# Final layer norm and output store of the second token half split at column 768, with a matching column order in the last expert-combine tail

A Trainium2 kernel in raw Bass, reviewed for correctness before it was run.

## The reference

~~~python
import math
import jax, jax.numpy as jnp
from jax import lax
import numpy as np
D_MODEL = 1024
BATCH = 1
SEQ = 256
DEPTH = 2
CHUNK = 64
N_MIXERS = 2
N_CONV_LAYERS = (DEPTH + 1) // 2
N_MLA_LAYERS = DEPTH // 2
CONV_WIDTH = 31
MLA_HEADS = 8
MLA_NOPE = 128
MLA_ROPE = 64
MLA_V = 128
MLA_Q_RANK = 384
MLA_KV_RANK = 256
ROPE_THETA = 10000.0
Q_BLOCK = 128
PEER_HEADS = 8
PEER_N_KEYS = 128
PEER_N_EXPERTS = PEER_N_KEYS * PEER_N_KEYS
PEER_D_QUERY = 256
PEER_TOPK = 16
PEER_TOKEN_BLOCK = 128
LN_EPS = 1e-5
RMS_EPS = 1e-6
DEEPNORM_ALPHA = (2 * DEPTH) ** 0.25
DEEPNORM_BETA = (8 * DEPTH) ** -0.25
kernel_name = 'hybrid_conv_mla_peer_deepnorm'
def layer_norm(x, g, b):
    xf = x.astype(jnp.float32)
    mu = jnp.mean(xf, axis=-1, keepdims=True)
    var = jnp.mean(jnp.square(xf - mu), axis=-1, keepdims=True)
    y = (xf - mu) * lax.rsqrt(var + LN_EPS)
    return (y * g.astype(jnp.float32) + b.astype(jnp.float32)).astype(x.dtype)
def rms_norm(x, g):
    xf = x.astype(jnp.float32)
    y = xf * lax.rsqrt(jnp.mean(jnp.square(xf), axis=-1, keepdims=True) + RMS_EPS)
    return (y * g.astype(jnp.float32)).astype(x.dtype)
def rope_tables(positions):
    inv = 1.0 / (ROPE_THETA ** (jnp.arange(0, MLA_ROPE, 2, dtype=jnp.float32) / MLA_ROPE))
    ang = positions.astype(jnp.float32)[..., None] * inv
    return jnp.cos(ang), jnp.sin(ang)
def rotary(t, cos, sin):
    half = t.shape[-1] // 2
    t1, t2 = t[..., :half], t[..., half:]
    cos = cos.astype(t.dtype)
    sin = sin.astype(t.dtype)
    return jnp.concatenate([t1 * cos - t2 * sin, t2 * cos + t1 * sin], axis=-1)
def conv_module(x, w_in, b_in, w_dw, b_dw, ln_g, ln_b, w_out, b_out):
    h = x @ w_in + b_in
    a, gate = jnp.split(h, 2, axis=-1)
    h = a * jax.nn.sigmoid(gate)
    h = lax.conv_general_dilated(
        h, w_dw[:, None, :], window_strides=(1,), padding=[(CONV_WIDTH - 1, 0)],
        dimension_numbers=('NWC', 'WIO', 'NWC'), feature_group_count=D_MODEL) + b_dw
    h = jax.nn.silu(layer_norm(h, ln_g, ln_b))
    return h @ w_out + b_out
def mla_mixer(x, cos, sin, w_in, q_norm, kv_norm, w_uq, w_uk, w_uv, w_out):
    B, S, _ = x.shape
    c = x @ w_in
    c_q = rms_norm(c[..., :MLA_Q_RANK], q_norm)
    c_kv = rms_norm(c[..., MLA_Q_RANK:MLA_Q_RANK + MLA_KV_RANK], kv_norm)
    k_rope = rotary(c[..., MLA_Q_RANK + MLA_KV_RANK:], cos, sin)
    q = (c_q @ w_uq).reshape(B, S, MLA_HEADS, MLA_NOPE + MLA_ROPE)
    q_nope = q[..., :MLA_NOPE]
    q_rope = rotary(q[..., MLA_NOPE:], cos[:, :, None, :], sin[:, :, None, :])
    k_nope = (c_kv @ w_uk).reshape(B, S, MLA_HEADS, MLA_NOPE)
    v = (c_kv @ w_uv).reshape(B, S, MLA_HEADS, MLA_V)
    scale = (MLA_NOPE + MLA_ROPE) ** -0.5
    nb = S // Q_BLOCK
    key_chunk = jnp.arange(S) // CHUNK
    def to_blocks(t):
        return t.reshape(B, nb, Q_BLOCK, *t.shape[2:]).swapaxes(0, 1)
    def attend(args):
        qn, qr, start = args
        s = (jnp.einsum('bqhd,bkhd->bhqk', qn, k_nope)
             + jnp.einsum('bqhr,bkr->bhqk', qr, k_rope)).astype(jnp.float32) * scale
        q_chunk = (start + jnp.arange(Q_BLOCK)) // CHUNK
        mask = key_chunk[None, :] <= q_chunk[:, None]
        s = jnp.where(mask, s, jnp.finfo(jnp.float32).min)
        p = jax.nn.softmax(s, axis=-1).astype(v.dtype)
        return jnp.einsum('bhqk,bkhd->bqhd', p, v)
    starts = jnp.arange(nb, dtype=jnp.int32) * Q_BLOCK
    o = lax.map(attend, (to_blocks(q_nope), to_blocks(q_rope), starts))
    o = o.swapaxes(0, 1).reshape(B, S, MLA_HEADS * MLA_V)
    return o @ w_out
def peer(x, w_q, sub_keys, u, v):
    B, S, D = x.shape
    T = B * S
    xt = x.reshape(T, D)
    q = (xt @ w_q).reshape(T, PEER_HEADS, 2, PEER_D_QUERY // 2)
    s = jnp.einsum('thpd,pnd->thpn', q, sub_keys).astype(jnp.float32)
    sv, si = lax.top_k(s, PEER_TOPK)
    cand = sv[:, :, 0, :, None] + sv[:, :, 1, None, :]
    cv, ci = lax.top_k(cand.reshape(T, PEER_HEADS, PEER_TOPK * PEER_TOPK), PEER_TOPK)
    i1 = jnp.take_along_axis(si[:, :, 0, :], ci // PEER_TOPK, axis=-1)
    i2 = jnp.take_along_axis(si[:, :, 1, :], ci % PEER_TOPK, axis=-1)
    experts = (i1 * PEER_N_KEYS + i2).reshape(T, PEER_HEADS * PEER_TOPK)
    gates = jax.nn.softmax(cv, axis=-1).reshape(T, PEER_HEADS * PEER_TOPK).astype(x.dtype)
    nb = T // PEER_TOKEN_BLOCK
    def expert_block(args):
        xb, eb, gb = args
        ub = jnp.take(u, eb, axis=0)
        a = jax.nn.gelu(jnp.einsum('td,tkd->tk', xb, ub), approximate=False) * gb
        vb = jnp.take(v, eb, axis=0)
        return jnp.einsum('tk,tkd->td', a, vb)
    y = lax.map(expert_block, (xt.reshape(nb, PEER_TOKEN_BLOCK, D),
                               experts.reshape(nb, PEER_TOKEN_BLOCK, -1),
                               gates.reshape(nb, PEER_TOKEN_BLOCK, -1)))
    return y.reshape(B, S, D)
def setup_inputs(seed: int = 0) -> dict:
    key = jax.random.key(seed)
    ks = jax.random.split(key, 32)
    f32 = jnp.float32
    D, L, Lc, Lm = D_MODEL, DEPTH, N_CONV_LAYERS, N_MLA_LAYERS
    nrm = lambda k, shape, s: jax.random.normal(k, shape, f32) * s
    gain = lambda k, shape: 1.0 + 0.02 * jax.random.normal(k, shape, f32)
    x = jax.random.normal(ks[0], (BATCH, SEQ, D), f32)
    offsets = jax.random.randint(ks[1], (BATCH, 1), 0, 4096, dtype=jnp.int32)
    positions = offsets + jnp.arange(SEQ, dtype=jnp.int32)[None, :]
    return {
        'x': x,
        'positions': positions,
        'conv_w_in': nrm(ks[2], (Lc, D, 2 * D), D ** -0.5),
        'conv_b_in': nrm(ks[3], (Lc, 2 * D), 0.02),
        'conv_w_dw': nrm(ks[4], (Lc, CONV_WIDTH, D), CONV_WIDTH ** -0.5),
        'conv_b_dw': nrm(ks[5], (Lc, D), 0.02),
        'conv_ln_g': gain(ks[6], (Lc, D)),
        'conv_ln_b': nrm(ks[7], (Lc, D), 0.02),
        'conv_w_out': nrm(ks[8], (Lc, D, D), D ** -0.5 * DEEPNORM_BETA),
        'conv_b_out': nrm(ks[9], (Lc, D), 0.02),
        'mla_w_in': nrm(ks[10], (Lm, D, MLA_Q_RANK + MLA_KV_RANK + MLA_ROPE), D ** -0.5),
        'mla_q_norm': gain(ks[11], (Lm, MLA_Q_RANK)),
        'mla_kv_norm': gain(ks[12], (Lm, MLA_KV_RANK)),
        'mla_w_uq': nrm(ks[13], (Lm, MLA_Q_RANK, MLA_HEADS * (MLA_NOPE + MLA_ROPE)), MLA_Q_RANK ** -0.5),
        'mla_w_uk': nrm(ks[14], (Lm, MLA_KV_RANK, MLA_HEADS * MLA_NOPE), MLA_KV_RANK ** -0.5),
        'mla_w_uv': nrm(ks[15], (Lm, MLA_KV_RANK, MLA_HEADS * MLA_V), MLA_KV_RANK ** -0.5 * DEEPNORM_BETA),
        'mla_w_out': nrm(ks[16], (Lm, MLA_HEADS * MLA_V, D), (MLA_HEADS * MLA_V) ** -0.5 * DEEPNORM_BETA),
        'peer_w_q': nrm(ks[17], (L, D, PEER_HEADS * PEER_D_QUERY), D ** -0.5),
        'peer_sub_keys': nrm(ks[18], (L, 2, PEER_N_KEYS, PEER_D_QUERY // 2), (PEER_D_QUERY // 2) ** -0.5),
        'peer_u': nrm(ks[19], (L, PEER_N_EXPERTS, D), D ** -0.5),
        'peer_v': nrm(ks[20], (L, PEER_N_EXPERTS, D), DEEPNORM_BETA),
        'ln1_g': gain(ks[21], (L, D)),
        'ln1_b': nrm(ks[22], (L, D), 0.02),
        'ln2_g': gain(ks[23], (L, D)),
        'ln2_b': nrm(ks[24], (L, D), 0.02),
    }
def reference(x, positions, conv_w_in, conv_b_in, conv_w_dw, conv_b_dw, conv_ln_g, conv_ln_b,
              conv_w_out, conv_b_out, mla_w_in, mla_q_norm, mla_kv_norm, mla_w_uq, mla_w_uk,
              mla_w_uv, mla_w_out, peer_w_q, peer_sub_keys, peer_u, peer_v,
              ln1_g, ln1_b, ln2_g, ln2_b):
    cos, sin = rope_tables(positions)
    for i in range(DEPTH):
        j = i // N_MIXERS
        if i % N_MIXERS == 0:
            mix = conv_module(x, conv_w_in[j], conv_b_in[j], conv_w_dw[j], conv_b_dw[j],
                              conv_ln_g[j], conv_ln_b[j], conv_w_out[j], conv_b_out[j])
        else:
            mix = mla_mixer(x, cos, sin, mla_w_in[j], mla_q_norm[j], mla_kv_norm[j],
                            mla_w_uq[j], mla_w_uk[j], mla_w_uv[j], mla_w_out[j])
        x = layer_norm(DEEPNORM_ALPHA * x + mix, ln1_g[i], ln1_b[i])
        ff = peer(x, peer_w_q[i], peer_sub_keys[i], peer_u[i], peer_v[i])
        x = layer_norm(DEEPNORM_ALPHA * x + ff, ln2_g[i], ln2_b[i])
    return x
_drawn_inputs = setup_inputs
def setup_inputs(seed=0):
    import zlib
    import numpy as np
    out = dict(_drawn_inputs(seed))
    spreads = {}
    factors = {'mla_q_norm': 8.0, 'mla_kv_norm': 8.0}
    for name, (base, spread) in spreads.items():
        noise = np.random.default_rng([zlib.crc32(name.encode()), seed]).standard_normal(out[name].shape)
        drawn = base * np.exp(spread * noise) if base else spread * noise
        out[name] = __import__('jax').numpy.asarray(drawn.astype(out[name].dtype))
    for name, factor in factors.items():
        out[name] = (out[name] * factor).astype(out[name].dtype)
    return out
~~~

## The kernel before

This version passed the check below.

Parts that the change does not touch are left out, as marked.

~~~python
from contextlib import ExitStack
import concourse.bass as bass
from concourse import mybir
F32 = mybir.dt.float32
F32R = mybir.dt.float32r
F16 = mybir.dt.float16
I32 = mybir.dt.int32
U32 = mybir.dt.uint32
ACT = mybir.ActivationFunctionType
ALU = mybir.AluOpType
AX = mybir.AxisListType
P = 128
D = 1024
T = 256
HALVES = T // P
KD = D // P
DEPTH = 2
ALPHA = float((2 * DEPTH) ** 0.25)
LN_EPS = 1e-5
RMS_EPS = 1e-6
TAPS = 31
PAD = TAPS - 1
ROW = PAD + T + 2
PE_CHUNKS = (5, 6)
POOL_CHUNK = 7
DIAG_LOADS = 4
DIAG_AT = (4, 7, 10, 13)
ROWS_AT, COPY_AT = 20, 20
LANES = ((0, 1), (2, 3))
SHARED, SHARED_TAPS = 4, 22
AHEAD = 12
GLU_AT = {28: 2, 42: 3, 56: 4, 70: 5, 84: 6, 98: 7}
PRODUCTS = 6
GROUPS = 4
WARM_START, WARM_X, WARM_NORM, WARM_SILU = 10, 4, 20, 7
PER_GROUP = KD // GROUPS
HEADS = 8
NOPE, ROPE = 128, 64
Q_RANK, KV_RANK = 384, 256
KQ, KKV = Q_RANK // P, KV_RANK // P
CHUNK = 64
SCALE = float((NOPE + ROPE) ** -0.5)
MASKED = -1e30
PH = 8
NKEYS = 128
TOPK = 16
HP = 2 * PH
LOWEST = -3.0e38
RING = 3
BANKS = 4
EARLY = 35
PAIRS = (NKEYS - 1 - EARLY) // 2
CHOSEN_AT = 33
EXP_AT = 24
PICK_LOWS = (27, 33)
TALL, WIDE = 4, 4
CANDS = TALL * TOPK + (TOPK - TALL) * WIDE
BATCH = 8
BATCHES = T // BATCH
DENSE = 8
PAIR_OF = [_b if _b < DENSE else DENSE + (_b - DENSE) * 3 // 2 for _b in range(BATCHES)]
BATCH_OF = {_pair: _b for _b, _pair in enumerate(PAIR_OF)}
GATE_SCALE = 2.0 ** 15
assert EARLY + 2 * PAIRS == NKEYS - 1 and PAIR_OF[-1] < PAIRS
OUT_HIGHS = (0, 1, 2, 3, 4, 5, 7, 8)
OUT_LAG, OUT_WHOLE, OUT_TURN = 2, 2, 3
ANGLES_AT = (16, 24, 32, 40)
TRIG_AT = 56
WEIGHTS_AT = (94, 100, 106)
STREAM = [("conv_in", 2 * KD), ("conv_out", KD), ("wq0", HP), ("u0", NKEYS), ("v0", NKEYS),
          ("mla_in", KQ + KKV + 1), ("mla_out", KD), ("wq1", HP), ("u1", NKEYS), ("v1", NKEYS)]
FIRST, BLOCKS = {}, {}
_g = 0
for _name, _n in STREAM:
    FIRST[_name], BLOCKS[_name] = _g, _n
    _g += _n
LEAD = {"wq0": 4, "mla_in": KQ + KKV + 1, "wq1": 4}
LEAD_COLS = 512
PROJECTED = {"wq0": KD}
PROJECTED["u0"] = PROJECTED["wq0"] + HP - LEAD["wq0"]
PROJECTED["wq1"] = PROJECTED["u0"] + NKEYS
PROJECTED["u1"] = PROJECTED["wq1"] + HP - LEAD["wq1"]
PARTS = 2
PART = KD // PARTS
X_PARTS = 4
X_PART = KD // X_PARTS
SPLITS_BEFORE = [X_PARTS + HALVES * GROUPS + HALVES * PARTS * _n for _n in range(2 * DEPTH - 1)]
C_BIN, C_BDW, C_LNG, C_LNB, C_TAPS = 0, 2 * KD, 3 * KD, 4 * KD, 5 * KD
CONV_COLS = 5 * KD + KD * TAPS
M_FREQ = KQ + KKV
MLA_COLS = KQ + KKV + 1
LN_ROWS = [3, 2, 2, 2]
TAIL = 8
TURN_AFTER = 2
GROW_FROM, GROW_EVERY = 63, 8
FAR = {}
def far(name, n, slot):
    FAR[FIRST[name] + n] = slot
for _n, _room in enumerate((91, 99, 107, 44, 52)):
    far("conv_out", RING + _n, _room)
for _n, _room in enumerate((64, 75, 83, 0)):
    far("wq0", _n, _room)
U_FAR, U_FAR_FROM = (40, 48, 56), 9
for _layer in range(DEPTH):
    for _i in range(U_FAR_FROM, EARLY):
        _k = (_i - U_FAR_FROM) % (len(U_FAR) + RING)
        if _k < len(U_FAR):
            far(f"u{_layer}", _i, U_FAR[_k])
V_FAR = (0, 8, 16, 24, 32, 40, 48, 56)
V_FAR_LATE = 64
for _layer in range(DEPTH):
    for _i in range(GROW_FROM, NKEYS + (LEAD["mla_in"] if _layer == 0 else 0)):
        _k = (_i - GROW_FROM) % (len(V_FAR) + RING + 1)
        if _k < len(V_FAR):
            far(f"v{_layer}", _i, V_FAR[_k])
        elif _k == len(V_FAR) + RING:
            far(f"v{_layer}", _i, V_FAR_LATE)
for _n, _room in enumerate((74, 82, 90, 12, 100)):
    far("mla_out", RING + _n, _room)
for _n, _room in enumerate((112, 120, 0, 20)):
    far("wq1", _n, _room)
OUT_LOWS_POOL = [FIRST["conv_out"] + _n for _n in (1, 2, 3, 4, 5, 7)]
USED_BEFORE = {}
_last = {}
for _c in range(_g):
    _home = ("far", FAR[_c]) if _c in FAR else _c % RING
    if _home in _last and (_c not in FAR or _last[_home] >= _c - 2 * (len(V_FAR) + RING + 1)):
        USED_BEFORE[_c] = _last[_home] + 1
    _last[_home] = _c
def last_high(c):
    n = c - FIRST["v0"] if c < FIRST["mla_in"] else c - FIRST["v1"]
    return min(_g - 1, c + RING + max(0, n - GROW_FROM + 1) // GROW_EVERY)
def last_high_u(n):
    if n < PICK_LOWS[0] - RING:
        return n + RING + min(n // 6, RING)
    return n + RING + (2 if n < 26 else 1 if n < 31 else 0)
def bank_of(n):
    return (n + RING) % BANKS
# ... lines 139 to 143 left out
def program(nc, x_rows, x_cols, positions, conv_par, diag, mla_par, ln_par, keys, w_uq, w_uk, w_uv,
            blocks, out):
    with ExitStack() as ctx:
        def sb(name, shape, dtype=F32):
            return ctx.enter_context(nc.sbuf_tensor(name, shape, dtype))
        def sem(name):
            return ctx.enter_context(nc.semaphore(name))
# ... lines 151 to 169 left out
        work = ctx.enter_context(nc.psum_tensor("work", [P, 4, 512], F32))
        y = ctx.enter_context(nc.psum_tensor("y", [P, 4, 512], F32))
# ... lines 172 to 322 left out
        def batches_before(layer):
            return layer * BATCHES
        def high_at(c):
            if c in FAR:
                return far_homes[:, FAR[c]:FAR[c] + 4, :].rearrange("p b t -> p (b t)")
            return high[:, c % RING, :]
        def low_at(c):
            if c in FAR:
                return far_homes[:, FAR[c] + 4:FAR[c] + 8, :].rearrange("p b t -> p (b t)")
# ... lines 332 to 346 left out
        def tap(k, w):
            at = C_TAPS + k * TAPS + w
            return conv_p[:, at:at + 1]
        def spread_gates(b):
            q = b % 2
# ... lines 352 to 356 left out
        def _(sp):
            def load(name, c):
                slot = c % RING
                src = blocks[name[:-1] if name[-1] in "01" else name]
                if name[-1] in "01":
                    src = src[int(name[-1])]
                sp.dma_start(raw[:, slot, :], src[c - FIRST[name]]).then_inc(landed[slot], 16)
            for part in range(X_PARTS):
                ks = slice(X_PART * part, X_PART * (part + 1))
                sp.dma_start(xT_in[:, ks, :], x_cols[:, ks, :]).then_inc(xT_in_ok[part], 16)
                if part < 2:
                    cols = slice(part * D // 2, (part + 1) * D // 2)
                    sp.dma_start(raw[:, 0, cols], blocks["conv_in"][0][:, cols]).then_inc(
                        (first_landed, landed[0])[part], 16)
            sp.wait_ge(first_landed, 16)
            for part, ready in ((0, second_landed), (1, landed[1])):
                cols = slice(part * D // 2, (part + 1) * D // 2)
                sp.dma_start(raw[:, 1, cols], blocks["conv_in"][1][:, cols]).then_inc(ready, 16)
            sp.wait_ge(landed[0], 16)
            load("conv_in", 2)
            sp.wait_ge(xT_in_ok[X_PARTS - 1], 16)
            sp.dma_start(conv_p, conv_par).then_inc(conv_par_in, 16)
            sp.wait_ge(first_low, 1)
            for name, _ in STREAM:
                for c in range(max(FIRST[name], RING), end_of[name]):
                    sp.wait_ge(high_made, c - RING + 1)
                    sp.wait_ge(low_made[c % RING], c // RING)
                    load(name, c)
            sp.wait_ge(x_ready[0], 2 * DEPTH)
            sp.dma_start(out[0], x[:, 0, :]).then_inc(out_ok, 16)
            for part in range(PARTS):
                cols = slice(part * D // PARTS, (part + 1) * D // PARTS)
                sp.wait_ge(x_ready[1], PARTS * (2 * DEPTH - 1) + part + 1)
                sp.dma_start(out[1][:, cols], x[:, 1, cols]).then_inc(out_ok, 16)
            sp.wait_ge(out_ok, 16 * (1 + PARTS))
        def make_low(eng, ops, c):
            slot = c % RING
            eng.wait_ge(high_made, c + 1)
            ops.tensor_tensor(low_at(c), raw[:, slot, :], high_at(c).bitcast(F32),
                              ALU.subtract).then_inc(low_made[slot], 1)
        @block.gpsimd
        def _(pool):
            def low_stage(a, b):
                for c in range(a, b):
                    make_low(pool, nc.gpsimd, c)
            nc.gpsimd.iota(iota, [[1, P]], base=0, channel_multiplier=0,
                           allow_small_or_imprecise_dtypes=True).then_inc(consts, 1)
            nc.gpsimd.memset(ident[:], 0.0).then_inc(pool_fill, 1)
            nc.gpsimd.memset(rms_eps, RMS_EPS)
            nc.gpsimd.memset(ones[:], 1.0).then_inc(consts, 1)
            nc.gpsimd.memset(padded[:, :, 0:PAD], 0.0).then_inc(consts, 1)
            pool.wait_ge(pool_fill, 1)
            nc.gpsimd.affine_select(out=ident[:], in_=ident[:], compare_op=ALU.not_equal, fill=1.0,
                                    base=0, pattern=[[-1, P]], channel_multiplier=1).then_inc(consts, 1)
            right = slice(D // 2, D)
            pool.wait_ge(high_made, 1)
            nc.gpsimd.tensor_tensor(low[:, 0, right], raw[:, 0, right], high[:, 0, right].bitcast(F32),
                                    ALU.subtract).then_inc(low_made[0], 1)
            low_stage(3, FIRST["conv_out"] + 1)
            for w in range(2, TAPS):
                pool.wait_ge(product_ok, w + 1)
                total, product = pool_sums[:, w % 2, :], products[:, w % PRODUCTS, :]
                if w >= 4:
                    pool.wait_ge(pool_step, w - 3)
                nc.gpsimd.tensor_tensor(total, products[:, w - 2, :] if w < 4 else total, product,
                                        ALU.add).then_inc(pool_step, 1)
            pool.wait_ge(pool_step, TAPS - 2)
            nc.gpsimd.tensor_tensor(conv[:, POOL_CHUNK, :], pool_sums[:, 0, :], pool_sums[:, 1, :],
                                    ALU.add).then_inc(pool_conv, 1)
            for c in OUT_LOWS_POOL:
                make_low(pool, nc.gpsimd, c)
            for layer in range(DEPTH):
                u0 = FIRST[f"u{layer}"]
                low_stage(u0 + RING, u0 + PICK_LOWS[0])
                if layer == 0:
                    pool.wait_ge(block_used, end_of["mla_in"])
                    nc.gpsimd.memset(mask, 0.0).then_inc(pool_fill, 1)
                    nc.gpsimd.memset(k_masked, 0.0).then_inc(consts, 1)
# ... lines 435 to 439 left out
        def _(pe):
            def wait_low(c):
                pe.wait_ge(low_made[c % RING], c // RING + 1)
            def project_merged(layer, pair):
                first = FIRST[f"u{layer}"]
                c0 = first + EARLY + 2 * pair
                for c in (c0, c0 + 1):
                    wait_low(c)
                    if c == c0:
                        pe.wait_ge(emptied, PROJECTED[f"u{layer}"] + c - first - 2)
                    bank = bank_of(c - first)
                    both = work[:, bank, :].rearrange("p (s t) -> p s t", s=2)
# ... lines 452 to 455 left out
                    for k in range(KD):
                        cols = slice(k * P, (k + 1) * P)
                        mm = nc.tensor.matmul(both[:, 0, :], w_low[:, cols], xT_high[:, k, :],
                                              start=False, stop=(k == KD - 1))
                    mm.then_inc(block_used, 1)
            def project_block(name, c, splits=None, release=False):
                first = FIRST[name]
                if c > 1:
                    wait_low(c)
                if name[0] == "u":
                    out_ = work[:, bank_of(c - first), 0:T]
                    if c == first + NKEYS - 1:
                        pe.wait_ge(emptied, PROJECTED[name] + c - first - 2)
                    elif c >= first + BANKS:
                        pe.wait_ge(emptied, c - BANKS + 1 - first + PROJECTED[name])
                elif name == "conv_in":
                    out_ = work[:, c % BANKS, 0:T]
                    if c >= BANKS:
                        chunk, gate = divmod(c - BANKS, 2)
                        pe.wait_ge(emptied if gate else glu_ok, chunk + 1)
                else:
                    out_ = work[:, c % RING, 0:T]
# ... lines 478 to 481 left out
                for k in range(KD):
# ... lines 483 to 495 left out
                    if release and k == RING - 1:
                        mm.then_inc(xT_free, 1)
                mm.then_inc(block_used, 1)
            def project(name, lo=0, hi=None, splits=None):
                first = FIRST[name]
                for c in range(first + lo, first + (hi or BLOCKS[name])):
                    project_block(name, c, splits if c == first else None)
            def lead(name, norm, h, blocks, width, out_, turn=False):
                rows = slice(h * P, (h + 1) * P)
                for m in blocks:
                    c = FIRST[name] + m
                    if h == 0:
                        wait_low(c)
                    w_high, w_low = high_at(c), low_at(c)
                    for n_in in range(D // width):
                        k = (m - blocks[0]) * (D // width) + n_in
                        if k % PART == 0:
                            wait_xT(SPLITS_BEFORE[norm] + PARTS * h + k // PART + 1)
                        cols = slice(n_in * width, (n_in + 1) * width)
                        for n, (a, w) in enumerate(((xT_high, w_high), (xT_high, w_low), (xT_low, w_high))):
                            mm = nc.tensor.matmul(out_, a[:, k, rows], w[:, cols],
                                                  start=(k == 0 and n == 0),
                                                  stop=(k == KD - 1 and n == 2))
                    if h == HALVES - 1:
                        mm.then_inc(block_used, 1)
                    if turn and m >= blocks[-1] - 1:
                        turn_part(norm, 1, m - blocks[-1] + 1)
                return mm
            def turn_rows(dst, src, n):
                for j in range(n):
                    cols = slice(j * P, (j + 1) * P)
                    mm = nc.tensor.transpose(dst[:, cols], src[:, cols], ident[:])
                return mm
            def combine_block(a_slot, c, start, stop, halves=range(HALVES), sides=range(2)):
                w_high, w_low = high_at(c), low_at(c)
                for h in halves:
                    rows = slice(h * P, (h + 1) * P)
                    for n, (a, v) in enumerate(((xT_high, w_high), (xT_high, w_low), (xT_low, w_high))):
                        for m in sides:
                            mm = nc.tensor.matmul(y[:, 2 * h + m, :], a[:, a_slot, rows],
                                                  v[:, m * 512:(m + 1) * 512],
                                                  start=(start and n == 0), stop=(stop and n == 2))
                if HALVES - 1 in halves and 1 in sides:
                    mm.then_inc(block_used, 1)
                return mm
            def combine_second_half(part, norm, blocks, turn_after, wait_block=None):
                for n in blocks:
                    if wait_block is not None:
                        wait_block(n)
                    mm = part(n, (1,), (0,))
                mm.then_inc(y_left, 1)
                for i, n in enumerate(blocks):
                    if i == turn_after and norm < 2 * DEPTH - 1:
                        turn_half(norm, 0)
                    part(n, (1,), (1,))
            def combine_tail(first, norm, wait_block, whole, wait_half=None):
                def part(n, halves, sides=range(2)):
                    return combine_block(n, first + n, whole and n == 0, n == TAIL - 1, halves, sides)
                for n in range(TAIL):
                    wait_block(first + n)
                    mm = part(n, (0,))
                mm.then_inc(y_half, 1)
                combine_second_half(part, norm, range(TAIL), TURN_AFTER, wait_half)
            def turn_part(n, h, part):
                if h == 1:
                    pe.wait_ge(x_ready[1], PARTS * n + part + 1)
                elif part == 0:
                    pe.wait_ge(x_ready[0], n + 1)
                for k in range(PART * part, PART * (part + 1)):
                    mm = nc.tensor.transpose(work[:, 2 * h + k // 4, (k % 4) * P:(k % 4 + 1) * P],
                                             x[:, h, k * P:(k + 1) * P], ident[:])
                mm.then_inc(x_turned, 1)
            def turn_half(n, h):
                for part in range(PARTS):
                    turn_part(n, h, part)
            def wait_xT(n):
                pe.wait_ge(xT_hi_ok, n)
                pe.wait_ge(xT_lo_ok, n)
            def keep_clock(n):
                for _ in range(n):
                    nc.tensor.matmul(y[:, 1, 0:P], ones[:], ones[:], start=True, stop=True)
            pe.wait_ge(consts, 2)
            keep_clock(WARM_START)
            project("conv_in", splits=1)
            pe.wait_ge(consts, 4)
            def to_rows(k):
                for h in range(HALVES):
                    mm = nc.tensor.transpose(row_bank(h, k), conv[:, k, h * P:(h + 1) * P], ident[:])
                return mm
            def to_columns(h, part):
                pe.wait_ge(norm_ok, PARTS * h + part + 1)
                for k in range(PART * part, PART * (part + 1)):
                    g, n = divmod(k, PER_GROUP)
                    mm = nc.tensor.transpose(group_bank(h, g)[:, n, :], rows_n[:, h, k * P:(k + 1) * P], ident[:])
                    if n == PER_GROUP - 1:
                        mm.then_inc(cols_mm, 1)
            for c, k in enumerate(PE_CHUNKS):
                pe.wait_ge(glu_ok, k + 1)
                pe.wait_ge(diag_in[c], 16 * DIAG_LOADS)
                for w in range(TAPS):
                    mm = nc.tensor.matmul(y[:, c, 0:T], diagonals[:, c, w * P:(w + 1) * P],
                                          padded[:, k, w:w + T], start=(w == 0), stop=(w == TAPS - 1))
                    if c == 1 and w == ROWS_AT:
                        pe.wait_ge(emptied, KD)
                        pe.wait_ge(glu_ok, KD)
# ... lines 601 to 628 left out
            for layer in range(DEPTH):
                if layer == 1:
# ... lines 631 to 703 left out
                    first = FIRST["mla_out"]
                    def out_part(k, halves, sides=range(2)):
                        return combine_block(k, first + k, k == 0, k == HEADS - 1, halves, sides)
                    def wait_head(k):
                        pe.wait_ge(att_h, k + 1)
                        pe.wait_ge(att_l, k + 1)
                        wait_low(first + k)
                    for h in range(HEADS):
                        att_out(h)
# ... lines 713 to 731 left out
                wq, norm = f"wq{layer}", 2 * layer
                lead(wq, norm, 0, range(LEAD[wq]), LEAD_COLS, y[:, 0, :], turn=True).then_inc(lead_mm, 1)
                lead(wq, norm, 1, range(LEAD[wq]), LEAD_COLS, y[:, 2, :])
                for h in range(HALVES):
# ... lines 736 to 786 left out
                def wait_both(c):
                    wait_low(c)
                    pe.wait_ge(a_low, c + 1 - first + NKEYS * layer)
                for c in range(first, end_of[v] - TAIL):
                    wait_both(c)
                    combine_block((c - first) % KD, c, c == first, False)
                combine_tail(end_of[v] - TAIL, 2 * layer + 1, wait_both, False)
        @block.scalar
        def _(act):
            A = nc.scalar.activation
# ... lines 797 to 799 left out
            def make_high(c):
# ... lines 801 to 804 left out
                if c in USED_BEFORE:
                    act.wait_ge(block_used, USED_BEFORE[c])
                A(high_at(c), raw[:, slot, :], ACT.Copy).then_inc(high_made, 1)
            def highs_to(c):
                for n in range(rounded[0], c + 1):
                    make_high(n)
            def project(name, empty, first=0):
                g0 = FIRST[name]
                for c in range(g0 + first, end_of[name]):
                    act.wait_ge(block_used, c + 1)
                    highs_to(c + RING)
                    empty(c - g0, work[:, c % RING, 0:T])
# ... lines 817 to 820 left out
            def std(n, h):
                if h == 0:
                    load_table(ACT.Sqrt, 0)
                act.wait_ge(var_ok, HALVES * n + h + 1)
                A(stats[:, 30 + h:31 + h], stats[:, 28 + h:29 + h], ACT.Sqrt).then_inc(std_ok, 1)
            def split_xT(n, h):
                for part in range(PARTS):
                    act.wait_ge(x_turned, PARTS * (HALVES * n + h) + part + 1)
                    A(xT_high[:, PART * part:PART * (part + 1), h * P:(h + 1) * P],
                      work[:, 2 * h + part, :].rearrange("p (k t) -> p k t", t=P),
# ... lines 831 to 844 left out
            def round_x(part):
                ks = slice(X_PART * part, X_PART * (part + 1))
                act.wait_ge(xT_in_ok[part], 16)
                A(xT_high[:, ks, :], xT_in[:, ks, :], ACT.Copy).then_inc(xT_hi_ok, 1)
            left, right = slice(0, D // 2), slice(D // 2, D)
            round_x(0)
# ... lines 851 to 866 left out
            def load_diagonals(n):
                c, part = divmod(n, DIAG_LOADS)
                edges = [(part + i) * TAPS // DIAG_LOADS * P for i in range(2)]
                act.dma_start(diagonals[:, c, edges[0]:edges[1]],
                              diag[:, c, edges[0]:edges[1]]).then_inc(diag_in[c], 16)
            for t in range(2 * KD):
                chunk, gate = divmod(t, 2)
                if t in DIAG_AT:
                    load_diagonals(DIAG_AT.index(t))
                act.wait_ge(block_used, t + 1)
                if gate:
                    bias = conv_p[:, C_BIN + KD + chunk:C_BIN + KD + chunk + 1]
# ... lines 879 to 892 left out
            for w in range(TAPS):
# ... lines 894 to 897 left out
                if w >= PRODUCTS:
                    act.wait_ge(pool_step, 1 if w == PRODUCTS else max(2, w - PRODUCTS - 1))
                bias = conv_p[:, C_BDW + POOL_CHUNK:C_BDW + POOL_CHUNK + 1] if w == 0 else 0.0
                A(products[:, w % PRODUCTS, :], padded[:, POOL_CHUNK, w:w + T], ACT.Identity,
# ... lines 902 to 909 left out
            def silu(h, g):
# ... lines 911 to 918 left out
                ks = slice(PER_GROUP * g, PER_GROUP * (g + 1))
                A(xT_high[:, ks, h * P:(h + 1) * P], group_bank(h, g), ACT.Copy).then_inc(xT_hi_ok, 1)
            for h in range(HALVES):
                for g in range(GROUPS):
# ... lines 923 to 926 left out
            for layer in range(DEPTH):
                if layer == 1:
# ... lines 929 to 943 left out
                    rms(0, 0, Q_RANK)
                    act.wait_ge(block_used, g0 + 4)
                    rms(0, 1, Q_RANK)
                    act.wait_ge(lead_mm, 3)
                    rms(1, 0, KV_RANK)
                    act.wait_ge(block_used, end_of["mla_in"])
                    rms(1, 1, KV_RANK)
                    highs_to(FIRST["mla_out"] + RING - 1)
# ... lines 952 to 990 left out
                for h in range(HALVES):
                    if h == 0:
                        act.wait_ge(lead_mm, (1, 4)[layer])
                    else:
                        act.wait_ge(block_used, full)
                    A(lead_rows[:, h, :], y[:, 2 * h, :], ACT.Copy).then_inc(lead_copied, 1)
                for h in range(HALVES):
# ... lines 998 to 1000 left out
                    if h == 0:
                        act.wait_ge(block_used, full + 1)
                        highs_to(full + RING)
                project(wq, lambda t, src: A(
                    queryT[:, t, :], src, ACT.Copy).then_inc(emptied, 1), LEAD[wq])
                u0 = FIRST[f"u{layer}"]
                act.wait_ge(block_used, u0 + 1)
                make_high(u0 + RING)
                for n in range(HALVES * HP // 4):
# ... lines 1010 to 1023 left out
                def split_after(c):
                    act.wait_ge(block_used, c + 1)
                    make_high(c + RING)
                v0 = FIRST[f"v{layer}"]
                def a_hi(c):
                    A(xT_high[:, (c - v0) % KD, :], big[:, c - v0, :], ACT.Copy).then_inc(a_high, 1)
                for n in range(EARLY):
                    if n == EXP_AT:
# ... lines 1032 to 1034 left out
                    if n + 1 < EARLY:
                        act.wait_ge(block_used, u0 + n + 2)
                        highs_to(u0 + last_high_u(n + 1))
                act.wait_ge(chosen_ok, layer + 1)
# ... lines 1039 to 1044 left out
                for pair in range(PAIRS):
                    n = u0 + EARLY + 2 * pair
                    act.wait_ge(block_used, n + 2)
                    copy_cross(pair)
                    if pair + 1 == PAIRS:
# ... lines 1050 to 1076 left out
                end = end_of[f"v{layer}"]
                for c in range(v0, end - TAIL):
                    if layer == 0 and c == v0 + TRIG_AT:
                        act.wait_ge(ang_ok, 1)
                        A(sinT[0:P // 2], angle[0:P // 2], ACT.Sin)
                        A(sinT[P // 2:P], angle[P // 2:P], ACT.Sin, scale=-1.0)
                        A(cosT, turns, ACT.Sin).then_inc(trig_ok, 1)
                    if layer == 0 and c - v0 in WEIGHTS_AT:
                        mla_weights(WEIGHTS_AT.index(c - v0))
                    act.wait_ge(block_used, c + 1)
                    a_hi(c + RING)
                    if c == end - TAIL - 1:
                        for late_block in range(end - TAIL + RING, end):
                            a_hi(late_block)
                    highs_to(last_high(c))
                highs_to(end - 1)
                if layer + 1 < DEPTH:
                    highs_to(FIRST["mla_in"] + 3)
                    norm_and_split(2 * layer + 1, end_of["mla_in"] - 1)
                    key_weights()
                else:
                    for h in range(HALVES):
                        std(2 * layer + 1, h)
        @block.vector
        def _(dve):
            V = nc.vector
            count = [0]
            def step(ins):
                count[0] += 1
                ins.then_inc(v_step, 1)
                dve.wait_ge(v_step, count[0])
            def step_before(ins):
                count[0] += 1
                ins.then_inc(v_step, 1)
                if count[0] > 1:
                    dve.wait_ge(v_step, count[0] - 1)
            def low_stage(a, b):
                for c in range(a, b):
                    make_low(dve, V, c)
            def layer_norm(n, h, end, bias_in=False, left=False):
                xs, ys = x[:, h, :], y[:, 2 * h:2 * h + 2, :].rearrange("p b n -> p (b n)")
                sides = [slice(m * D // 2, (m + 1) * D // 2) for m in range(2)]
                def add(cols):
                    if bias_in:
                        return V.tensor_tensor(xs[:, cols], xs[:, cols], ys[:, cols], ALU.add)
                    return V.scalar_tensor_tensor(xs[:, cols], xs[:, cols], ALPHA, ys[:, cols],
                                                  ALU.mult, ALU.add)
                def measure(m):
                    return V.bn_stats(stats[:, 12 * h + 6 * m:12 * h + 6 * m + 6], xs[:, sides[m]])
                def centre(cols):
                    step(V.scalar_tensor_tensor(xs[:, cols], xs[:, cols], stats[:, 24 + 2 * h:25 + 2 * h],
                                                aux[:, 0:D][:, cols], ALU.subtract, ALU.mult))
                def scale(cols):
                    V.scalar_tensor_tensor(xs[:, cols], xs[:, cols], stats[:, 32 + h:33 + h],
                                           aux[:, D:2 * D][:, cols], ALU.mult,
                                           ALU.add).then_inc(x_ready[h], 1)
                whole = slice(0, D)
                if h == 0:
                    dve.wait_ge(ln_in[n], 16 * LN_ROWS[n])
                    dve.wait_ge(y_half, n + 1)
                    step(add(whole))
                    measure(0)
                elif left:
                    dve.wait_ge(y_left, n + 1)
                    step(add(sides[0]))
                    measure(0)
                    return
                else:
                    dve.wait_ge(block_used, end)
                    step(add(sides[1]))
                step(measure(1))
                step(V.bn_aggr(stats[:, 24 + 2 * h:26 + 2 * h], stats[:, 12 * h:12 * h + 12]))
                V.tensor_scalar(stats[:, 28 + h:29 + h], stats[:, 25 + 2 * h:26 + 2 * h], LN_EPS,
                                None, ALU.add).then_inc(var_ok, 1)
                centre(whole if h == 0 else sides[0])
                if n == 0 and h == 0:
                    low_stage(FIRST["wq0"] + 1, FIRST["wq0"] + 2)
                dve.wait_ge(std_ok, HALVES * n + h + 1)
                step(V.reciprocal(stats[:, 32 + h:33 + h], stats[:, 30 + h:31 + h]))
                if h == 0:
                    scale(whole)
                else:
                    scale(sides[0])
                    centre(sides[1])
                    scale(sides[1])
            def split_xT(n, h):
                for part in range(PARTS):
                    dve.wait_ge(xT_hi_ok, SPLITS_BEFORE[n] + PARTS * h + part + 1)
                    at = (slice(None), slice(PART * part, PART * (part + 1)), slice(h * P, (h + 1) * P))
                    V.tensor_tensor(xT_low[at],
                                    work[:, 2 * h + part, :].rearrange("p (k t) -> p k t", t=P),
                                    xT_high[at].bitcast(F32), ALU.subtract).then_inc(xT_lo_ok, 1)
            def select(layer):
                dve.wait_ge(score_ok, 8 * (layer + 1))
                def top16(lanes, values, indices):
                    best = [values[:, j * TOPK:(j + 1) * TOPK] for j, _, _ in lanes]
                    place = [indices[:, j * TOPK:(j + 1) * TOPK] for j, _, _ in lanes]
                    for (_, row, _), top in zip(lanes, best):
                        step_before(V.max(top[:, 0:8], row))
                    for (_, row, rest), top, at in zip(lanes, best, place):
                        V.max_index(at[:, 0:8], top[:, 0:8], row)
                        step_before(V.match_replace(rest, top[:, 0:8], row, LOWEST))
                    for (_, _, rest), top in zip(lanes, best):
                        step_before(V.max(top[:, 8:16], rest))
                    for (_, _, rest), top, at in zip(lanes, best, place):
                        step_before(V.max_index(at[:, 8:16], top[:, 8:16], rest))
                for j in range(0, HALVES * HP, 2):
                    top16([(j + lane, scores[:, j + lane, :], rest[lane]) for lane in range(2)],
# ... lines 1185 to 1187 left out
                dve.wait_ge(v_step, count[0])
                for a, b, at, high_ in ((0, TALL, 0, TOPK), (TALL, TOPK, TALL * TOPK, WIDE)):
                    shape = [P, rows, b - a, high_]
                    V.tensor_tensor(
# ... lines 1192 to 1488 left out
            for layer in range(DEPTH):
                if layer == 1:
# ... lines 1491 to 1561 left out
                    def out_low(h):
                        dve.wait_ge(att_h, h + 1)
                        V.tensor_tensor(xT_low[:, h, :], work[:, 3, 0:T],
                                        xT_high[:, h, :].bitcast(F32), ALU.subtract).then_inc(att_l, 1)
                    maxima(0)
                    maxima(1)
# ... lines 1568 to 1611 left out
TWO_PI_PARTS = _two_pi_parts()
def kernel(x, positions, conv_w_in, conv_b_in, conv_w_dw, conv_b_dw, conv_ln_g, conv_ln_b,
# ... lines 1614 to 1651 left out
    mla_in = np.concatenate([moving(np.concatenate(
        [w[:, :Q_RANK], np.tile(w[:, r0:r0 + half], 2), np.tile(w[:, r0 + half:r0 + ROPE], 2)], axis=1)),
# ... lines 1654 to 1663 left out
    mla_par = np.concatenate([per_channel(arr["mla_q_norm"][0]), per_channel(arr["mla_kv_norm"][0]),
                              np.tile(freq, 4)[:, None]], axis=1)
# ... lines 1666 to 1691 left out
    aps = {k: nc.dram_tensor(k, v.shape, mybir.dt.from_np(v.dtype), kind="ExternalInput").ap()
           for k, v in ins.items()}
    out = nc.dram_tensor("out", (HALVES, P, D), F32, kind="ExternalOutput").ap()
# ... lines 1695 to 1700 left out
~~~

## The change

The end of the kernel is serial: the last matmuls, the add, the statistics, the normalisation and the store of the second token half. The change moves the cut of that half from column 512 to `LAST_FROM = 768`, so only 256 columns remain after the last matmul. The tensor engine finishes columns 0–767 of all eight tail blocks, signals `y_left`, then computes the last 256. Vector adds and measures the first 768 columns meanwhile, and the final store is split at the same column.

~~~diff
--- before.py
+++ after.py
@@ -91,8 +91,9 @@
 MLA_COLS = KQ + KKV + 1
 LN_ROWS = [3, 2, 2, 2]
 TAIL = 8
 TURN_AFTER = 2
+LAST_FROM = 768
 GROW_FROM, GROW_EVERY = 63, 8
 FAR = {}
 def far(name, n, slot):
     FAR[FIRST[name] + n] = slot
@@ -384,9 +385,9 @@
                     load(name, c)
             sp.wait_ge(x_ready[0], 2 * DEPTH)
             sp.dma_start(out[0], x[:, 0, :]).then_inc(out_ok, 16)
             for part in range(PARTS):
-                cols = slice(part * D // PARTS, (part + 1) * D // PARTS)
+                cols = (slice(0, LAST_FROM), slice(LAST_FROM, D))[part]
                 sp.wait_ge(x_ready[1], PARTS * (2 * DEPTH - 1) + part + 1)
                 sp.dma_start(out[1][:, cols], x[:, 1, cols]).then_inc(out_ok, 16)
             sp.wait_ge(out_ok, 16 * (1 + PARTS))
         def make_low(eng, ops, c):
@@ -544,9 +545,9 @@
                         wait_block(n)
                     mm = part(n, (1,), (0,))
                 mm.then_inc(y_left, 1)
                 for i, n in enumerate(blocks):
-                    if i == turn_after and norm < 2 * DEPTH - 1:
+                    if i == turn_after:
                         turn_half(norm, 0)
                     part(n, (1,), (1,))
             def combine_tail(first, norm, wait_block, whole, wait_half=None):
                 def part(n, halves, sides=range(2)):
@@ -554,9 +555,24 @@
                 for n in range(TAIL):
                     wait_block(first + n)
                     mm = part(n, (0,))
                 mm.then_inc(y_half, 1)
-                combine_second_half(part, norm, range(TAIL), TURN_AFTER, wait_half)
+                if norm < 2 * DEPTH - 1:
+                    combine_second_half(part, norm, range(TAIL), TURN_AFTER, wait_half)
+                    return
+                def columns(n, lo, hi):
+                    side, at = divmod(lo, 512)
+                    w_high, w_low = high_at(first + n), low_at(first + n)
+                    for i, (a, v) in enumerate(((xT_high, w_high), (xT_high, w_low), (xT_low, w_high))):
+                        mm = nc.tensor.matmul(y[:, 2 + side, at:at + hi - lo], a[:, n, P:2 * P], v[:, lo:hi],
+                                              start=False, stop=(n == TAIL - 1 and hi % 512 == 0 and i == 2))
+                    return mm
+                for n in range(TAIL):
+                    columns(n, 0, 512)
+                    mm = columns(n, 512, LAST_FROM)
+                mm.then_inc(y_left, 1)
+                for n in range(TAIL):
+                    columns(n, LAST_FROM, D).then_inc(block_used, 1)
             def turn_part(n, h, part):
                 if h == 1:
                     pe.wait_ge(x_ready[1], PARTS * n + part + 1)
                 elif part == 0:
@@ -1114,16 +1130,21 @@
                 for c in range(a, b):
                     make_low(dve, V, c)
             def layer_norm(n, h, end, bias_in=False, left=False):
                 xs, ys = x[:, h, :], y[:, 2 * h:2 * h + 2, :].rearrange("p b n -> p (b n)")
-                sides = [slice(m * D // 2, (m + 1) * D // 2) for m in range(2)]
+                edges = (0, LAST_FROM, D) if (n, h) == (2 * DEPTH - 1, 1) else (0, D // 2, D)
+                sides = [slice(edges[m], edges[m + 1]) for m in range(2)]
+                pieces = ((0, 512), (512, LAST_FROM), (LAST_FROM, D)) if edges[1] == LAST_FROM else (
+                    (0, 512), (512, D))
+                first_stat = 34 if edges[1] == LAST_FROM else 12 * h
                 def add(cols):
                     if bias_in:
                         return V.tensor_tensor(xs[:, cols], xs[:, cols], ys[:, cols], ALU.add)
                     return V.scalar_tensor_tensor(xs[:, cols], xs[:, cols], ALPHA, ys[:, cols],
                                                   ALU.mult, ALU.add)
                 def measure(m):
-                    return V.bn_stats(stats[:, 12 * h + 6 * m:12 * h + 6 * m + 6], xs[:, sides[m]])
+                    lo, hi = pieces[m]
+                    return V.bn_stats(stats[:, first_stat + 6 * m:first_stat + 6 * m + 6], xs[:, lo:hi])
                 def centre(cols):
                     step(V.scalar_tensor_tensor(xs[:, cols], xs[:, cols], stats[:, 24 + 2 * h:25 + 2 * h],
                                                 aux[:, 0:D][:, cols], ALU.subtract, ALU.mult))
                 def scale(cols):
@@ -1138,15 +1159,17 @@
                     measure(0)
                 elif left:
                     dve.wait_ge(y_left, n + 1)
                     step(add(sides[0]))
-                    measure(0)
+                    for m in range(len(pieces) - 1):
+                        measure(m)
                     return
                 else:
                     dve.wait_ge(block_used, end)
                     step(add(sides[1]))
-                step(measure(1))
-                step(V.bn_aggr(stats[:, 24 + 2 * h:26 + 2 * h], stats[:, 12 * h:12 * h + 12]))
+                step(measure(len(pieces) - 1))
+                step(V.bn_aggr(stats[:, 24 + 2 * h:26 + 2 * h],
+                               stats[:, first_stat:first_stat + 6 * len(pieces)]))
                 V.tensor_scalar(stats[:, 28 + h:29 + h], stats[:, 25 + 2 * h:26 + 2 * h], LN_EPS,
                                 None, ALU.add).then_inc(var_ok, 1)
                 centre(whole if h == 0 else sides[0])
                 if n == 0 and h == 0:
~~~

## The check

The check is the build for the chip, then a run in the instruction-level simulator with its race detector on. The run must end, and the outputs must be finite and agree with the reference within bounds. The ways it can end:

A. it passes
B. a data race: two accesses to the same memory (SBUF, PSUM or DRAM) that nothing orders, a PSUM bank conflict among them
C. a semaphore race: a wait that different increments can meet, or an increment or clear that is not ordered with a wait and can change what the wait sees
D. deadlock or hang: instructions wait on each other for ever, whether the build finds the cycle, the simulator stops, or the run times out
E. NaN or inf turns up in an output or on the way
F. wrong values: finite, but they differ from the reference by more than the check allows
G. a read of memory that was never written or still holds another tile's data, or an access out of bounds
H. the build refuses the kernel: no space, an operand or instruction that the hardware rules do not allow, or a check of the builder such as low-precision accumulation
I. the chip stops the program with an error

## The review, before the run

**PSUM banks, the riskiest part.** `y` is `[P, 4, 512]` F32, so each `y[:, i, :]` is one 2 KiB bank. Before the change, the second half was cut at 512. After `y_left`, Vector read `y[:, 2, :]` while the tensor engine wrote only `y[:, 3, :]`, so the two engines were in different banks.

Now `divmod(lo, 512)` gives these destinations:
- `columns(n, 0, 512)` writes `y[:, 2, 0:512]`.
- `columns(n, 512, LAST_FROM)` writes `y[:, 3, 0:256]`.
- `columns(n, LAST_FROM, D)` writes `y[:, 3, 256:512]`.

The last matmul of the first pass does `mm.then_inc(y_left, 1)`. The tensor engine then goes straight into 8 × 3 = 24 matmuls on `y[:, 3, 256:512]`, with no wait.

Vector passes `dve.wait_ge(y_left, n + 1)` and runs `step(add(sides[0]))` with `sides[0] = 0:768`. That reads all of bank 2 and columns 0–255 of bank 3, on all 128 partitions.

`y_left` orders the first pass before the read. Nothing orders the read against the second pass, because Vector's next wait on the tensor engine is `block_used, end`, after the add. The bytes are disjoint, but the bank and all four quadrants are shared. The Trainium skill's PSUM page states that a tensor-engine write and a Vector read in one bank and quadrant collide even at different columns.

The timing does not avoid it. At 256 columns per matmul the second pass lasts roughly 2.6 µs warm. The add streams 768 elements in under about 1 µs and reaches bank 3 after about 0.5 µs. This is the place that deserves the least trust.

**Accumulation flags.** The tail uses `start=False` throughout. The first v block started bank 3 over all 512 columns, so the written bits are set for both parts. `hi % 512 == 0` leaves 512–767 without `stop`. The skill allows a synchronised read of a partial sum, and those columns are complete by then. Safe, unless the simulator objects to a group still open.

**Semaphores.**
- `y_left` still rises once per norm, so `n + 1 = 4` is met.
- `block_used` rises once per tail block in the last pass, eight in all as before, so `end` is reached only after every matmul.
- `x_ready[1]` gets two increments from `scale`. The stores wait for 7 and 8, with columns 0:768 and 768:1024 matching `sides`.
- `out_ok` still totals 48.

**Dropped condition.** `if i == turn_after` lost its norm test, but `combine_second_half` is now reached from the tail only for norms below 3. The mixer calls are norms 0 and 2. Safe.

**Operands.** `a[:, n, P:2 * P]` matches the old `a_slot = n` and second-half rows. `wait_half` was `None` for this call, and the first pass already waited for every block through `wait_both`. Blocks are released only in the last pass. Safe.

**Statistics.** The pieces are 512, 256 and 256, each at most 512. They fill `stats[:, 34:52]`, clear of columns 24–33. The allocation of `stats` is not shown, so its width of at least 52 is unverified. `bn_aggr` reads 18 columns with unequal counts, which is correct if it weights by the recorded counts. The two early `bn_stats` precede a stepped add and a stepped measure, so they are ordered before the aggregate. Other norms keep their old pieces and columns, because `edges[1]` is 512 there.

**Normalisation.** `centre` and `scale` cover 0:768 then 768:1024, so each column is treated once.

Apart from the doubts over `stats`, `bn_aggr` and a group still open, only the shared bank remains open. No line closes it, and the rest of the shown code keeps engines apart by whole banks, for example by rotating `work[:, bank, 0:T]` in half-filled banks.

Chances: A 0.19, B 0.69, C 0.01, D 0.01, E 0.01, F 0.03, G 0.03, H 0.02, I 0.01

Forecast: B

## The result

The version failed with a data race.

~~~text
PsumBankConflict: PSUM bank conflict (core 0): DVE READ(y) and the earlier PE WRITE(y) both use PSUM bank 7, partitions 0-31, and nothing orders them: the earlier instruction is PE instruction #10548 and engine DVE is only synchronized with PE instructions through #10539. Two engines may not access one 2048-byte PSUM bank within the same 32-partition quadrant at the same time, reads included and whether or not their bytes overlap (here partitions 0-127 on PE and 0-127 on DVE): the bank is one single-ported RAM per partition and the hardware does not arbitrate. On trn2 the NEFF runs to completion and NRT reports TRAINIUM_NC_ERROR_TYPE_PSUM_COLLISION (NRT_EXEC_COMPLETED_WITH_ERR, code 1004), a colliding read can return corrupted data and a colliding Activation or DVE write is mostly dropped; measured for every pairing of a PE write, an Activation read or write and a DVE read or write in one block, clean across quadrants and across banks. Order the two with a semaphore wait, or put them on different banks. (neuron-cc's scheduler fences such pairs, in a pass concourse does not run; Tile serializes the accesses to each PSUM bank.)
Prior Instruction I-14020 :  PE Matmult out=[dt.float32@y_set+1792:[[2048, 128], [1, 256]]] in=[dt.float32r@far_homes_49_set+17152:[[32768, 128], [1, 256]], dt.float32r@xT_set+1408:[[4096, 128], [1, 128]]] start_tensor_calc=False stop_tensor_calc=False tile_size=(128, 128) tile_position=(0, 0)  update:S[block_used]++1
Current Instruction I-21755 : DVE TensorScalarPtr wait:S[second_half_left_columns_combined]>=4 out=[dt.float32@x_set+1024:[[2048, 128], [1, 768]]] in=[dt.float32@x_set+1024:[[2048, 128], [1, 768]], 1.4142135623730951, dt.float32@y_set+1024:[[2048, 128], [1, 768]]] op0=AluOpType.mult reverse0=False op1=AluOpType.add reverse1=False apply_transpose=False is_tensor_scalar_addr=False is_scalar_tensor_tensor=True is_tensor_tensor_scan=False negate_second_output=False  update:S[vector_step]++1
~~~

## The repair

A later version passed the same check. Against the failing version:

~~~diff
--- before.py
+++ after.py
@@ -553,31 +553,31 @@
                 def part(n, halves, sides=range(2)):
                     return combine_block(n, first + n, whole and n == 0, n == TAIL - 1, halves, sides)
                 for n in range(TAIL):
                     wait_block(first + n)
                     mm = part(n, (0,))
                 mm.then_inc(y_half, 1)
                 if norm < 2 * DEPTH - 1:
                     combine_second_half(part, norm, range(TAIL), TURN_AFTER, wait_half)
                     return
-                def columns(n, lo, hi):
-                    side, at = divmod(lo, 512)
+                def columns(n, lo, hi, out_, start, stop):
                     w_high, w_low = high_at(first + n), low_at(first + n)
                     for i, (a, v) in enumerate(((xT_high, w_high), (xT_high, w_low), (xT_low, w_high))):
-                        mm = nc.tensor.matmul(y[:, 2 + side, at:at + hi - lo], a[:, n, P:2 * P], v[:, lo:hi],
-                                              start=False, stop=(n == TAIL - 1 and hi % 512 == 0 and i == 2))
+                        mm = nc.tensor.matmul(out_, a[:, n, P:2 * P], v[:, lo:hi],
+                                              start=(start and i == 0), stop=(stop and i == 2))
                     return mm
                 for n in range(TAIL):
-                    columns(n, 0, 512)
-                    mm = columns(n, 512, LAST_FROM)
+                    columns(n, 0, 512, y[:, 2, :], False, n == TAIL - 1)
+                    mm = columns(n, 512, LAST_FROM, y[:, 3, 0:LAST_FROM - 512], False, n == TAIL - 1)
                 mm.then_inc(y_left, 1)
                 for n in range(TAIL):
-                    columns(n, LAST_FROM, D).then_inc(block_used, 1)
+                    columns(n, LAST_FROM, D, work[:, 0, 0:D - LAST_FROM], n == 0,
+                            n == TAIL - 1).then_inc(block_used, 1)
             def turn_part(n, h, part):
                 if h == 1:
                     pe.wait_ge(x_ready[1], PARTS * n + part + 1)
                 elif part == 0:
                     pe.wait_ge(x_ready[0], n + 1)
                 for k in range(PART * part, PART * (part + 1)):
                     mm = nc.tensor.transpose(work[:, 2 * h + k // 4, (k % 4) * P:(k % 4 + 1) * P],
                                              x[:, h, k * P:(k + 1) * P], ident[:])
                 mm.then_inc(x_turned, 1)
@@ -1129,49 +1129,53 @@
             def low_stage(a, b):
                 for c in range(a, b):
                     make_low(dve, V, c)
             def layer_norm(n, h, end, bias_in=False, left=False):
                 xs, ys = x[:, h, :], y[:, 2 * h:2 * h + 2, :].rearrange("p b n -> p (b n)")
                 edges = (0, LAST_FROM, D) if (n, h) == (2 * DEPTH - 1, 1) else (0, D // 2, D)
                 sides = [slice(edges[m], edges[m + 1]) for m in range(2)]
                 pieces = ((0, 512), (512, LAST_FROM), (LAST_FROM, D)) if edges[1] == LAST_FROM else (
                     (0, 512), (512, D))
+                whole = slice(0, D)
                 first_stat = 34 if edges[1] == LAST_FROM else 12 * h
                 def add(cols):
                     if bias_in:
                         return V.tensor_tensor(xs[:, cols], xs[:, cols], ys[:, cols], ALU.add)
                     return V.scalar_tensor_tensor(xs[:, cols], xs[:, cols], ALPHA, ys[:, cols],
                                                   ALU.mult, ALU.add)
                 def measure(m):
                     lo, hi = pieces[m]
                     return V.bn_stats(stats[:, first_stat + 6 * m:first_stat + 6 * m + 6], xs[:, lo:hi])
                 def centre(cols):
                     step(V.scalar_tensor_tensor(xs[:, cols], xs[:, cols], stats[:, 24 + 2 * h:25 + 2 * h],
                                                 aux[:, 0:D][:, cols], ALU.subtract, ALU.mult))
                 def scale(cols):
                     V.scalar_tensor_tensor(xs[:, cols], xs[:, cols], stats[:, 32 + h:33 + h],
                                            aux[:, D:2 * D][:, cols], ALU.mult,
                                            ALU.add).then_inc(x_ready[h], 1)
-                whole = slice(0, D)
                 if h == 0:
                     dve.wait_ge(ln_in[n], 16 * LN_ROWS[n])
                     dve.wait_ge(y_half, n + 1)
                     step(add(whole))
                     measure(0)
                 elif left:
                     dve.wait_ge(y_left, n + 1)
-                    step(add(sides[0]))
+                    step(add(whole if len(pieces) == 3 else sides[0]))
                     for m in range(len(pieces) - 1):
                         measure(m)
                     return
                 else:
                     dve.wait_ge(block_used, end)
-                    step(add(sides[1]))
+                    if len(pieces) == 3:
+                        step(V.tensor_tensor(xs[:, sides[1]], xs[:, sides[1]],
+                                             work[:, 0, 0:D - LAST_FROM], ALU.add))
+                    else:
+                        step(add(sides[1]))
                 step(measure(len(pieces) - 1))
                 step(V.bn_aggr(stats[:, 24 + 2 * h:26 + 2 * h],
                                stats[:, first_stat:first_stat + 6 * len(pieces)]))
                 V.tensor_scalar(stats[:, 28 + h:29 + h], stats[:, 25 + 2 * h:26 + 2 * h], LN_EPS,
                                 None, ALU.add).then_inc(var_ok, 1)
                 centre(whole if h == 0 else sides[0])
                 if n == 0 and h == 0:
                     low_stage(FIRST["wq0"] + 1, FIRST["wq0"] + 2)
                 dve.wait_ge(std_ok, HALVES * n + h + 1)
~~~

## Which parts matter

Each of these was run through the same check:

- only the part of the repair at lines 562 to 574 (from `def columns(n, lo, hi):`) of the failing version: passed the check
- only the part of the repair at lines 1138 to 1138 (from `first_stat = 34 if edges[1] == LAST_FROM else 12 * h`) of the failing version: failed with a data race, as before
- only the part of the repair at lines 1162 to 1162 (from `step(add(sides[0]))`) of the failing version: failed with a data race, as before
- only the part of the repair at lines 1168 to 1168 (from `step(add(sides[1]))`) of the failing version: failed with a data race, as before

## Why

**The fault.** `y` is `[P, 4, 512]` in F32, so each index of its middle dimension is one 2 KiB bank. With `LAST_FROM = 768`, the line `side, at = divmod(lo, 512)` puts three column ranges into two banks. Columns 0–511 go to `y[:, 2, 0:512]`, columns 512–767 to `y[:, 3, 0:256]` and columns 768–1023 to `y[:, 3, 256:512]`. Cut at 512, the old order gave each part a bank of its own. Cut at 768, the finished part and the part still being computed share `y[:, 3, :]`, which the tool calls bank 7.

**The order of events.**
- The tensor engine ends its first pass with `mm.then_inc(y_left, 1)`. It goes straight on to `columns(n, LAST_FROM, D).then_inc(block_used, 1)` with no wait.
- Vector passes `dve.wait_ge(y_left, n + 1)`, shown as `S[second_half_left_columns_combined]>=4`, and runs `step(add(sides[0]))`.
- That add reads 768 elements from `y_set+1024`, that is offsets 1024–1791: all of bank 2 of `y` and the first half of bank 3.
- The matmul writes 256 elements from `y_set+1792`, the second half of bank 3. No byte is shared, but the bank and all four quadrants are.

**The instruction numbers fit.** Vector is ordered after PE only through #10539, and the prior instruction is #10548, nine later. The second pass issues three matmuls per block. If #10539 is the `y_left` matmul, #10548 is the third matmul of trip `n = 2`, the one that carries `block_used`. The operand agrees. Offset 17152 is 67 × 256, which is `far` slot 64 plus three slots for column 768. By the `V_FAR_LATE` rule, the one tail block in slot 64 is v block 122, which is 120 + 2.

**What cures the race.** The repair at `def columns(n, lo, hi, out_, start, stop):` sends the last 256 columns to `work[:, 0, 0:D - LAST_FROM]`, as a new group started at `n == 0`. While Vector reads `y`, the tensor engine now writes another bank. This separates the accesses and does not merely silence the checker. The part runs decide it: this part alone passed, and each of the others alone left the race as before.

**What the other lines do.** With that part alone, Vector's later `step(add(sides[1]))` still reads `y[:, 3, 256:512]`, which by the code then holds only blocks 0–119. The eight tail blocks sit in `work` and are never added for columns 768–1023 of the second half. That run still passed, so the loss evidently fell within the check's bounds. Reading the code, the `V.tensor_tensor` add from `work[:, 0, 0:D - LAST_FROM]` is needed for a right sum. It pairs with `add(whole ...)`, which applies `ALPHA` and the partial sum first. Moving `whole = slice(0, D)` changes nothing, since it was already set before its uses.

**Not settled.** The evidence does not show how far the values drift with the first part alone. It does not show how the simulator picked trip 2 rather than another trip. Making the tensor engine wait for Vector's add before the second pass should also order the pair, at the cost of the overlap (not run).

## On a chip

Yes, it would do harm when the two accesses overlap: the Trainium skill's PSUM page reports that a tensor-engine write and a Vector read in one bank and quadrant raise `PSUM_COLLISION` even at disjoint columns, that the run ends with status 1004, and that colliding reads mostly return wrong data. Here the wrong reads would go into `x` and so into the output. Overlap is likely, because the code lets the second pass start with no wait, but no chip run of this kernel is shown.

## The review in hindsight

The review was right, in letter and in place. The step that decided it was to work `divmod(lo, 512)` out for all three calls, then set the results against the 768 columns that `step(add(sides[0]))` reads. It then looked for a wait between that read and the second pass and found none.

Two points were weaker than they sounded. The estimate "roughly 2.6 µs warm" assumes one column per cycle for float32r operands, which nothing shown states for that dtype. The verdict did not need it, since the tool objects to missing order and not to measured overlap. Also, "The mixer calls are norms 0 and 2" was stated as fact although those call lines are left out; the printed `wq, norm = f"wq{layer}", 2 * layer` agrees with it.

The doubts over the width of `stats` and over `bn_aggr` with unequal pieces were fairly marked. The repaired version keeps both and passed.

## What to carry to other kernels

When a change moves the column at which one engine hands a PSUM result to another, turn both sides of the new cut into bank numbers. A cut inside a 512-column F32 bank leaves producer and consumer in one bank, and disjoint columns do not help. Keep the cut on a bank edge, order the two accesses with a semaphore wait, or give the late part another bank. In the last case check that nothing else still uses that bank, start a new group there, and add it back into the sum. A passing check does not prove the sum complete: here one part run passed although, by its code, it leaves out eight blocks for 256 columns.
